# A change to a kernel

A Trainium2 kernel in Tile for eight cores. Each change is traced through the code before it is run; then its result is given, and at the end why.

## The inputs

From the reference program:

~~~python
D_MODEL = 1024
BATCH = 1
SEQ = 128
DEPTH = 1
DEC_BATCH = 1
DEC_SEQ = 1024
PAST_LEN = 128
GRID_W = 64
N_FOURIER_GROUPS = 4
FOURIER_GROUP = D_MODEL // 8
D_FOURIER = N_FOURIER_GROUPS * FOURIER_GROUP
N_HEADS = 8
QK_NOPE = D_MODEL // 16
QK_ROPE = D_MODEL // 32
V_DIM = D_MODEL // 16
Q_RANK = D_MODEL // 4
KV_RANK = D_MODEL // 8
D_ATTN = N_HEADS * V_DIM
ROPE_THETA = 10000.0
EPS = 1e-6
Q_BLOCK = 128
SPLITS = (D_FOURIER, D_FOURIER, Q_RANK, KV_RANK, QK_ROPE, D_ATTN, D_MODEL, D_MODEL)
D_IN = 2 * D_FOURIER + Q_RANK + KV_RANK + QK_ROPE + D_ATTN + 2 * D_MODEL
kernel_name = 'fnet_mla_gated_hybrid_dit_step'
_drawn_inputs = setup_float32
def setup_float32(seed: int = 0) -> dict:
    key = jax.random.key(0)
    ks = jax.random.split(key, 20)
    f32 = jnp.float32
    def nrm(k, shape, scale=1.0):
        return jax.random.normal(k, shape, dtype=f32) * scale
    return {
        'x_prompt': nrm(ks[0], (BATCH, SEQ, D_MODEL)),
        'x_sample': nrm(ks[1], (DEC_BATCH, DEC_SEQ, D_MODEL)),
        'cache_ckv': nrm(ks[2], (DEC_BATCH, DEPTH, PAST_LEN, KV_RANK)),
        'cache_krope': nrm(ks[3], (DEC_BATCH, DEPTH, PAST_LEN, QK_ROPE)),
        'c': nrm(ks[4], (DEC_BATCH, D_MODEL)),
        'c_ctx': nrm(ks[5], (D_MODEL,)),
        'w_ada': nrm(ks[6], (DEPTH, D_MODEL, 3 * D_MODEL), 0.5 * D_MODEL ** -0.5),
        'b_ada': nrm(ks[7], (DEPTH, 3 * D_MODEL), 0.02),
        'w_in': nrm(ks[8], (DEPTH, D_MODEL, D_IN), D_MODEL ** -0.5),
        'q_norm_g': 1.0 + nrm(ks[9], (DEPTH, Q_RANK), 0.02),
        'w_uq': nrm(ks[10], (DEPTH, Q_RANK, N_HEADS * (QK_NOPE + QK_ROPE)), Q_RANK ** -0.5),
        'kv_norm_g': 1.0 + nrm(ks[11], (DEPTH, KV_RANK), 0.02),
        'w_ukv': nrm(ks[12], (DEPTH, KV_RANK, N_HEADS * (QK_NOPE + V_DIM)), KV_RANK ** -0.5),
        'w_f_out': nrm(ks[13], (DEPTH, D_FOURIER, D_MODEL), D_FOURIER ** -0.5),
        'w_a_out': nrm(ks[14], (DEPTH, D_ATTN, D_MODEL), D_ATTN ** -0.5),
        'w_out': nrm(ks[15], (DEPTH, D_MODEL, D_MODEL), D_MODEL ** -0.5),
        'final_norm_g': 1.0 + nrm(ks[16], (D_MODEL,), 0.02),
    }
def setup_float32(seed=0):
    import zlib
    import numpy as np
    out = dict(_drawn_inputs(seed))
    spreads = {}
    factors = {'cache_ckv': 8.0,
     'cache_krope': 8.0,
     'q_norm_g': 8.0,
     'w_uq': 3.951,
     'final_norm_g': 2.857}
    for name, (base, spread) in spreads.items():
        noise = np.random.default_rng([zlib.crc32(name.encode()), seed]).standard_normal(out[name].shape)
        drawn = base * np.exp(spread * noise) if base else spread * noise
        out[name] = __import__('jax').numpy.asarray(drawn.astype(out[name].dtype))
    for name, factor in factors.items():
        out[name] = (out[name] * factor).astype(out[name].dtype)
    return out
def setup_inputs():
    return {k: jnp.asarray(v).astype(jnp.bfloat16) for k, v in setup_float32(0).items()}
~~~

## The kernel

This version passes the check below.

~~~python
import numpy as np
import concourse.bass as bass
import concourse.tile as tile
from concourse import mybir
from concourse.libnrt import PhysicalAddress
from concourse.kernels.custom_comms.operand import get_peer_info
ALLC = ("core_a", "core_b", "hbm")
G = [list(range(8))]
F32 = mybir.dt.float32
F16 = mybir.dt.float16
BF = mybir.dt.bfloat16
AF = mybir.ActivationFunctionType
ALU = mybir.AluOpType
EPS = 1e-6
QSCALE = 96.0 ** -0.5
def input_shard_spec():
    return {
        "x_prompt": (None, ALLC, None),
        "x_sample": (None, ALLC, None),
        "w_ada": (None, None, ALLC),
        "b_ada": (None, ALLC),
        "w_ukv": (None, None, ("core_a", "core_b")),
    }
def _tables():
    f16 = np.float16
    ident = np.eye(128)
    a = np.arange(128)
    ang = 2 * np.pi * np.outer(a, a) / 128
    tok = (a % 64) // 4
    blk = (tok[:, None] == tok[None, :]).astype(float)
    til = np.zeros((128, 128))
    til[2 * (a % 4) + a // 64, a] = 1.0
    for (d, c0, g) in ((0, 8, -1.0), (8, 0, 1.0), (16, 24, -1.0), (24, 16, 1.0)):
        for i in range(8):
            til[96 + c0 + i, d + i] = g
    cst = np.concatenate([ident, np.cos(ang), np.sin(ang), blk, til], 1).astype(f16)
    n = np.arange(1024)
    row, col = n // 64, n % 64
    inv = 10000.0 ** (-np.arange(0, 16, 2) / 16)
    ar, ac = row[:, None] * inv, col[:, None] * inv
    an = np.concatenate([ar, ar, ac, ac], -1)
    cos, sin = np.cos(an).T, np.sin(an).T
    rope = np.zeros((8, 128, 144), np.float32)
    for r in range(8):
        for p in range(2):
            t = 128 * r + 2 * np.arange(64) + p
            c0 = p * 64
            rope[r, 0:32, c0:c0 + 64] = cos[:, t]
            rope[r, 32:64, c0:c0 + 64] = sin[:, t]
        rope[r, 0:32, 128:144] = 1.0
        rope[r, 64:128] = rope[r, 0:64] * QSCALE
    loc = np.concatenate([2 * np.arange(64), 2 * np.arange(64) + 1])
    seq = np.zeros((2, 128, 2, 4, 512), f16)
    pr = np.zeros((2, 128, 2, 64), f16)
    tp = np.arange(128)
    for p in range(2):
        k = 2 * np.arange(512) + p
        for r in range(4):
            th = 2 * np.pi * ((np.outer(128 * r + loc, k)) % 1024) / 1024
            seq[p, :, 0, r] = np.cos(th)
            seq[p, :, 1, r] = -np.sin(th)
        kp = 2 * np.arange(64) + p
        th = 2 * np.pi * (np.outer(tp, kp) % 128) / 128
        pr[p, :, 0] = np.cos(th)
        pr[p, :, 1] = -np.sin(th)
    sg = np.ones((8, 128, 1), np.float32)
    sg[1::2] = -1.0
    rs = np.concatenate([rope, sg], 2)
    tab = np.concatenate([pr.reshape(2, 128, 128), seq.reshape(2, 128, 4096)], 2)
    return cst, rs, tab
def _chip(arm):
    base = arm.logical - arm.logical % 8
    cores = [PhysicalAddress(arm.pa.node_id, arm.pa.rid, pnc) for pnc in range(8)]
    return arm.logical % 8, {q.to_logical() - base: q for q in cores}
def kernel(tc, ins, outs):
    nc = tc.nc
    cst_n, rs_n, tab_n = _tables()
    cst_d = nc.inline_tensor(cst_n, name="cst_tab")
    rs_d = nc.inline_tensor(rs_n, name="rope_tab")
    tab_d = nc.inline_tensor(tab_n, name="seq_tab")
    V, A, P, T = nc.vector, nc.scalar, nc.gpsimd, nc.tensor
    from contextlib import ExitStack
    with ExitStack() as st:
        sb = st.enter_context(tc.sbuf_pool(name="sb", bufs=1))
        wk = st.enter_context(tc.sbuf_pool(name="wk", bufs=2))
        pmm = st.enter_context(tc.psum_pool(name="pmm", bufs=2))
        psm = st.enter_context(tc.psum_pool(name="psm", bufs=3))
        pst = st.enter_context(tc.psum_pool(name="pst", bufs=2))
        po = st.enter_context(tc.psum_pool(name="po", bufs=1))
        st.enter_context(tc.manual_schedule())
        def mm(dt=F32, n=512):
            return pmm.tile([128, n], dt, name="mm", tag="mm")
        def m2(dt=F32, n=512):
            return psm.tile([128, n], dt, name="m2", tag="ps")
        def pi(ap):
            return ap.rearrange("q (p i) -> q p i", p=2)
        def ip(ap):
            return ap.rearrange("q (i p) -> q p i", p=2)
        modA = sb.tile([128, 8, 6], F32, name="modA")
        ckvA = sb.tile([128, 8, 144], F16, name="ckvA")
        K = [sb.tile([128, 8, 144], F16, name=f"K{a}") for a in range(2)]
        Kc = [sb.tile([128, 128], F16, name=f"Kc{a}") for a in range(2)]
        Qs = sb.tile([128, 2, 8, 64], F16, name="Qs")
        Qp = sb.tile([128, 2, 8, 8], F16, name="Qp")
        uR = sb.tile([128, 8, 144], BF, name="uR")
        XR = sb.tile([128, 8, 144], BF, name="XR")
        H = sb.tile([128, 2, 8, 160], F16, name="H")
        Mr = sb.tile([128, 8, 144], BF, name="Mr")
        yA = [sb.tile([128, 8, 256], BF, name=f"yA{h}") for h in range(4)]
        yP = sb.tile([64, 8, 256], BF, name="yP")
        hT = H[:, 0]
        cc = st.enter_context(tc.collective(replica_groups=G, shared_outs=[modA[:], ckvA[:], K[0][0:96], K[1][0:96], Qs[0:96], Qp[0:96], uR[:], XR[:], H[:, 1], Mr[:], *[t[:] for t in yA], yP[:]], sems=17))
        S = list(cc.sems)
        def gather(out, in_, pat, a2a=False):
            s = S.pop(0)
            inc = cc.remote_dma_broadcast_einops(out, in_, remote_sem=s, **({"rearrange": pat} if a2a else {"repeat": pat}))
            cc.wait_inc(s, inc, acquire=[out])
        def to_peer(out, in_):
            s = S.pop(0)
            for arm in tc.SwitchCoreId([mybir.EngineType.Pool], n=128):
                r, chip = _chip(arm)
                i = get_peer_info(arm.pa, chip[r ^ 1])
                cc.remote_dma(out, in_, remote_sem=s, pid=i.peer_pid, routing_id=i.peer_routing_id, dma_engine_mask=i.peer_dma_mask)
                cc.wait_inc(s, bin(i.peer_dma_mask).count("1"), acquire=[out])
        def to_root(pairs, own=True):
            ss_ = [S.pop(0) for _ in pairs]
            for arm in tc.SwitchCoreId([mybir.EngineType.Pool], n=128):
                r, chip = _chip(arm)
                i = get_peer_info(arm.pa, chip[0])
                tot = sum(bin(get_peer_info(q, chip[0]).peer_dma_mask).count("1") for n, q in chip.items() if own or n)
                for s, (out, in_) in zip(ss_, pairs):
                    if own or r:
                        cc.remote_dma(out[:, r, :], in_, remote_sem=s, pid=i.peer_pid, routing_id=i.peer_routing_id, dma_engine_mask=i.peer_dma_mask)
                    if r == 0:
                        cc.wait_inc(s, tot, acquire=[out])
        hist = []
        def sync_dep(a, b):
            tc.add_manual_dep(a.ins, b.ins.name, mybir.DependencyInfo(mybir.DependencyClass.Sync, mybir.DependencyReason.DATA), reason="pace")
        def load(out, in_, lag=2, after=None):
            d = nc.sync.dma_start(out=out, in_=in_)
            if lag and len(hist) >= lag:
                sync_dep(d, hist[-lag])
            if after is not None:
                sync_dep(d, after)
            hist.append(d)
        winv = ins["w_in"][0].rearrange("(k p) n -> p k n", p=128)
        def wtile(name, n, tag=None):
            return sb.tile([128, 8, n], BF, name=name, tag=tag or name)
        xt = sb.tile([128, 1024], BF, name="xt")
        xp = sb.tile([128, 128], BF, name="xp")
        cs = sb.tile([128, 2, 8], BF, name="cs")
        wada = sb.tile([128, 8, 384], BF, name="wada", tag="wada")
        bada = sb.tile([128, 3], BF, name="bada")
        cst = sb.tile([128, 640], F16, name="cst")
        nc.scalar.dma_start(out=cs[:, 0, :], in_=ins["c"][0].rearrange("(p k) -> p k", k=8))
        nc.scalar.dma_start(out=cs[:, 1, :], in_=ins["c_ctx"].rearrange("(p k) -> p k", k=8))
        A.preload_act_table_set("natural_log_exp_and_others")
        wadav = ins["w_ada"][0].rearrange("(p k) n -> p k n", k=8)
        nc.sync.dma_start(out=wada[:, 0:4, :], in_=wadav[:, 0:4, :])
        nc.sync.dma_start(out=xp[:], in_=ins["x_prompt"][0].rearrange("t (k d) -> (t k) d", k=8))
        nc.sync.dma_start(out=xt[:], in_=ins["x_sample"][0])
        nc.sync.dma_start(out=wada[:, 4:8, :], in_=wadav[:, 4:8, :])
        nc.sync.dma_start(out=bada[:], in_=ins["b_ada"][0].rearrange("(i m) -> m i", i=3))
        nc.sync.dma_start(out=cst[:], in_=cst_d[:, :])
        ident, dftc = cst[:, 0:128], cst[:, 128:384]
        wlr = wtile("wlr", 416)
        load(wlr[:, 0:4, :], winv[:, 0:4, 1024:1440], 0)
        pid = nc.sync.partition_id()
        par = nc.sync.snap(pid % 2)
        onc = sb.tile([128, 2, 128], BF, name="onc")
        wrm = sb.tile([128, 512], BF, name="wrm")
        epsT = sb.tile([128, 1], F32, name="epsT")
        ss = sb.tile([128, 2], F32, name="ss")
        nm = sb.tile([128, 2, 5], F16, name="nm")
        Vt = sb.tile([128, 10, 2, 65], BF, name="Vt")
        V.memset(wrm[:], 1.0)
        V.memset(epsT[:], EPS)
        blk = sb.tile([128, 128], F32, name="blk")
        P.memset(blk[:], 1.0)
        for base, a, b in ((0, -8, 1), (7, 8, -1)):
            P.affine_select(blk[:].rearrange("p (g i) -> p g i", i=8), blk[:].rearrange("p (g i) -> p g i", i=8), pattern=[[a, 16], [0, 8]], compare_op=ALU.is_ge, fill=0.0, base=base, channel_multiplier=b)
        P.memset(H[:, 0, :, 144:160], 0.0)
        def warm(n):
            pw_ = po.tile([128, 512], F32, name="pwarm", tag="pr")
            for _ in range(n):
                T.matmul(pw_[:], wrm[:, 0:128], wrm[:], start=True, stop=True)
        warm(8)
        ex = sb.tile([128, 2, 8], F32, name="ex")
        A.activation(ex[:], cs[:], AF.Exp, scale=-1.0)
        V.tensor_scalar(ex[:], ex[:], 1.0, None, ALU.add)
        V.reciprocal(ex[:], ex[:])
        sc16 = sb.tile([128, 8, 2], F16, name="sc16")
        V.tensor_tensor(sc16[:].rearrange("p k c -> p c k"), ex[:], cs[:], ALU.mult)
        V.memset(onc[:, 0], 1.0 / 128)
        V.memset(onc[:, 1], 1.0 / 256)
        V.memset(nm[:], 0.0)
        P.memset(Vt[:, :, :, 64:65], 1.0)
        one2 = 2.0 ** -7 * (1 + 0x3C00 / 2.0 ** 23)
        def rows(t, v):
            ap = t[96:97] if v else t[96:128]
            if len(ap.shape) > 2:
                ap = ap.rearrange("p r c -> p (r c)") if len(ap.shape) == 3 else ap.rearrange("p a r c -> p (a r c)")
            P.memset(ap.bitcast(F32), one2 if v else 0.0)
        for t in (Qs, Qp, K[0], Kc[0], K[1], Kc[1]):
            rows(t, 0)
        for t in (K[0], Kc[0], K[1], Kc[1]):
            rows(t, 1)
        junk = sb.tile([128, 1024], BF, name="junk")
        rs = sb.tile([128, 2], F32, name="rs")
        A.activation(junk[:, 0:128], xp[:], AF.Square, accum_out=ss[:, 1:2])
        xhp = sb.tile([128, 128], F16, name="xhp")
        pss = pst.tile([128, 512], F32, name="pss", tag="s2")
        T.matmul(pss[:, 0:1], blk[:], ss[:, 1:2], start=True, stop=True)
        A.activation(junk[:], xt[:], AF.Square, accum_out=ss[:, 0:1])
        rsa = A.activation(rs[:, 0:1], ss[:, 0:1], AF.Ln, scale=1.0 / 1024, bias=epsT[:])
        A.activation(rs[:, 0:1], rs[:, 0:1], AF.Exp, scale=-0.5)
        A.activation(rs[:, 1:2], pss[:, 0:1], AF.Ln, scale=1.0 / 1024, bias=epsT[:])
        A.activation(rs[:, 1:2], rs[:, 1:2], AF.Exp, scale=-0.5)
        pa = mm()
        for kh in range(2):
            for i in range(3):
                for k in range(4 * kh, 4 * kh + 4):
                    T.matmul(pa[:, 2 * i:2 * i + 2], wada[:, k, i * 128:(i + 1) * 128], sc16[:, k, :], start=(k == 0 and i == 0), stop=(k == 7), skip_group_check=True)
            if kh == 0:
                warm(1)
        mods = sb.tile([128, 3, 2], F32, name="mods")
        madd = V.tensor_tensor(mods[:], pa[:, 0:6].rearrange("p (i c) -> p i c", c=2), bada[:].unsqueeze(2).broadcast_to([128, 3, 2]), ALU.add)
        gather(modA[:], mods[:].rearrange("p i c -> p (i c)"), "R p f -> S p R f")
        xh = sb.tile([128, 1024], F16, name="xh", tag="xh")
        for h in range(2):
            V.tensor_scalar(xh[:, 512 * h:512 * h + 512], xt[:, 512 * h:512 * h + 512], rs[:, 0:1], None, ALU.mult)
        rs_t = sb.tile([128, 145], F32, name="rs_t")
        load(wlr[:, 4:8, :], winv[:, 4:8, 1024:1440], 0, rsa)
        load(rs_t[:], rs_d[bass.ds(pid, 1)].rearrange("a p c -> (a p) c"), 0)
        rope, sg = rs_t[:, 0:144], rs_t[:, 144:145]
        kg = sb.tile([128, 3], BF, name="kg")
        nc.sync.dma_start(out=kg[:, 0:1], in_=ins["kv_norm_g"][0].rearrange("(k p) -> p k", p=128))
        nc.sync.dma_start(out=kg[:, 1:3], in_=ins["q_norm_g"][0].rearrange("(k p) -> p k", p=128))
        wuq = sb.tile([128, 2, 8, 96], BF, name="wuq")
        load(wuq[:], ins["w_uq"][0].rearrange("(k p) (h e) -> p k h e", p=128, h=8), 0)
        cch = sb.tile([128, 160], BF, name="cch")
        nc.sync.dma_start(out=cch[:, 0:128], in_=ins["cache_ckv"][0, 0])
        nc.sync.dma_start(out=cch[:, 128:160], in_=ins["cache_krope"][0, 0])
        wukv = sb.tile([128, 2, 128], BF, name="wukv")
        nc.sync.dma_start(out=wukv[:], in_=ins["w_ukv"][0].rearrange("p (a e) -> p a e", a=2))
        wu = wtile("wu", 512)
        wz = wtile("wz", 512)
        wg = [wtile(f"wg{i}", 512) for i in range(2)]
        def load_w(t, c0, lag=2, step=None, after=None, hs=(0, 1)):
            for h in hs:
                if step is None:
                    src = winv[:, :, c0 + 256 * h:c0 + 256 * h + 256]
                else:
                    src = winv[:, :, bass.ds(nc.sync.snap(par * step + c0 + 256 * h), 256)]
                load(t[:, :, 256 * h:256 * h + 256], src, lag, after)
        load_w(wz, 512, 0, 928, None, (0,))
        tab = sb.tile([128, 4224], F16, name="tab")
        tabv = tab_d[bass.ds(par, 1)].rearrange("a p c -> (a p) c")
        prt = tab[:, 0:128].rearrange("p (a b) -> p a b", a=2)
        seq = tab[:, 128:4224].rearrange("p (a b c) -> p a b c", a=2, b=4)
        wfa = sb.tile([128, 4, 1024], BF, name="wfa")
        def load_fa(name):
            nc.sync.dma_start(out=wfa[:], in_=ins[name][0].rearrange("(k p) n -> p k n", p=128))
        gB = sb.tile([128, 1024], BF, name="gB", tag="wada")
        gP = sb.tile([128, 128], BF, name="gP")
        g8 = sb.tile([8, 128], BF, name="g8")
        wo = sb.tile([128, 8, 1024], BF, name="wo")
        wov = ins["w_out"][0].rearrange("(k p) n -> p k n", p=128)
        warm(2)
        pts = []
        for h in range(2):
            pt = mm(F16, 512)
            pv = pt[:].rearrange("p (k c) -> p k c", k=4)
            pts.append(pv)
            for k in range(4):
                d0 = (2 * k + h) * 128
                T.transpose(pv[:, k, :], xh[:, d0:d0 + 128], ident)
        V.tensor_scalar(xhp[:], xp[:], rs[:, 1:2], None, ALU.mult)
        ptp = pst.tile([128, 1024], F16, name="ptp", tag="s2")
        T.transpose(ptp[:, 0:128], xhp[:], ident)
        warm(4)
        mv = modA[:].rearrange("p r (i c) -> p (r i) c", c=2)
        sc1 = sb.tile([128, 8, 2], F32, name="sc1")
        V.tensor_scalar(sc1[:], mv[:, 8:16, :], 1.0, None, ALU.add)
        tpm = sb.tile([128, 8, 16], F32, name="tpm")
        V.tensor_tensor(tpm[:], ptp[:, 0:128].rearrange("q (t k) -> q k t", k=8), sc1[:, :, 1:2].broadcast_to([128, 8, 16]), ALU.mult)
        V.tensor_tensor(hT[:, :, 128:144].rearrange("q k (p i) -> q k p i", p=2), tpm[:].rearrange("q k (i p) -> q k p i", p=2),
                        mv[:, 0:8, 1:2].unsqueeze(3).broadcast_to([128, 8, 2, 8]), ALU.add)
        for kk in range(8):
            pv = pts[kk % 2][:, kk // 2]
            if kk % 2 == 0:
                hv = V.tensor_scalar(pi(hT[:, kk, 0:128]), ip(pv), sc1[:, kk, 0:1], mv[:, kk, 0:1], ALU.mult, ALU.add)
            else:
                A.activation(pi(hT[:, kk, 0:128]), ip(pv), AF.Identity, scale=sc1[:, kk, 0:1], bias=mv[:, kk, 0:1])
        load_w(wz, 512, 0, 928, hv, (1,))
        to_peer(H[:, 1], H[:, 0])
        wr = sb.tile([128, 2, 8, 128], BF, name="wr")
        for (d, s, g) in ((96, 72, -1.0), (104, 64, 1.0), (112, 88, -1.0), (120, 80, 1.0)):
            P.tensor_scalar(wr[:, :, :, d:d + 8], wuq[:, :, :, s:s + 8], g, None, ALU.mult)
        kgf = sb.tile([128, 3], F32, name="kgf")
        wkv = sb.tile([128, 2, 2, 64], BF, name="wkv")
        wk_ap = wkv[:, 0].rearrange("c a e -> c (a e)")
        wv_ap = wkv[:, 1].rearrange("c a e -> c (a e)")
        c16 = sb.tile([128, 160], F16, name="c16")
        cT = sb.tile([128, 128], F16, name="cT")
        pl = m2()
        pk = m2()
        KO = (1, 0, 3, 2, 5, 4, 7, 6)
        for k in KO:
            for g, c0 in ((0, 256), (1, 0), (2, 128)):
                T.matmul(pl[:, 144 * g:144 * g + 144], wlr[:, k, c0:c0 + 128], hT[:, k, 0:144], start=(k == 1 and g == 0), stop=(k == 6), skip_group_check=True)
        for k in KO:
            T.matmul(pk[:, 0:144], wlr[:, k, 288:416], hT[:, k, 0:144], start=(k == 1), stop=(k == 6))
        sq = sb.tile([128, 432], BF, name="sq")
        A.activation(sq[:, 144:432], pl[:, 144:432], AF.Square)
        A.activation(sq[:, 0:144], pl[:, 0:144], AF.Square)
        krs = sb.tile([32, 144], F16, name="krs")
        kr0 = sb.tile([128, 144], F16, name="kr0")
        kt1 = sb.tile([32, 144], F32, name="kt1")
        kt2 = sb.tile([32, 144], F32, name="kt2")
        V.tensor_copy(kr0[96:128], pk[96:128, 0:144])
        V.tensor_copy(kgf[:], kg[:])
        V.tensor_copy(wr[:, :, :, 0:96], wuq[:])
        V.tensor_copy(c16[:], cch[:])
        V.tensor_tensor(kt1[:], pk[96:128, 0:144], rope[0:32, :], ALU.mult)
        uS = sb.tile([128, 4, 2, 144], BF, name="uS")
        def u_part(h):
            pu = mm()
            for t in range(2):
                g = 2 * h + t
                for k in range(8):
                    T.matmul(pu[:, t * 144:(t + 1) * 144], wu[:, k, g * 128:(g + 1) * 128], hT[:, k, 0:144], start=(k == 0), stop=(k == 7))
            return pu
        def u_evac(h, pu):
            A.copy(uS[:, 2 * h:2 * h + 2, 0, :], pu[:, 0:288].rearrange("p (a c) -> p a c", a=2))
            P.tensor_copy(uS[:, 2 * h:2 * h + 2, 1, :], uS[:, 2 * h:2 * h + 2, 0, :])
        pn = pst.tile([128, 512], F32, name="pn", tag="s2")
        pn2 = mm()
        pr_ = pst.tile([128, 512], F32, name="pr_", tag="s2")
        T.matmul(pn[:, 144:288], onc[:, 1], sq[:, 144:288], start=True, stop=False)
        T.matmul(pn[:, 144:288], onc[:, 1], sq[:, 288:432], start=False, stop=True)
        T.matmul(pn2[:, 0:144], onc[:, 0], sq[:, 0:144], start=True, stop=True)
        T.matmul(pr_[0:32, 0:144], cst[96:128, 512:544], kr0[96:128], start=True, stop=True)
        pc = mm(F16, 256)
        T.transpose(pc[:, 0:128], c16[:, 0:128], ident)
        T.transpose(pc[0:32, 128:256], c16[:, 128:160], ident)
        rl = sb.tile([128, 288], F32, name="rl")
        A.activation(rl[:, 144:288], pn[:, 144:288], AF.Ln, bias=epsT[:])
        A.activation(rl[:, 144:288], rl[:, 144:288], AF.Exp, scale=-0.5)
        A.activation(rl[:, 0:144], pn2[:, 0:144], AF.Ln, bias=epsT[:])
        A.activation(rl[:, 0:144], rl[:, 0:144], AF.Exp, scale=-0.5)
        A.preload_act_table_set("exp_and_others")
        warm(1)
        ckvn = sb.tile([128, 144], F16, name="ckvn")
        cqn = sb.tile([128, 2, 144], F16, name="cqn")
        for t in range(2):
            V.scalar_tensor_tensor(cqn[:, t, :], pl[:, 144 * (t + 1):144 * (t + 2)], kgf[:, t + 1:t + 2], rl[:, 144:288], ALU.mult, ALU.mult)
        kvn = V.scalar_tensor_tensor(ckvn[:], pl[:, 0:144], kgf[:, 0:1], rl[:, 0:144], ALU.mult, ALU.mult)
        V.tensor_tensor(kt2[:], pr_[0:32, 0:144], rope[32:64, :], ALU.mult)
        V.tensor_tensor(krs[:], kt1[:], kt2[:], ALU.add)
        V.tensor_copy(cT[:], pc[:, 0:128])
        for a in range(2):
            A.copy(Kc[a][64:96, :], pc[0:32, 128:256])
        load_w(wu, 0, 0, None, kvn, (0,))
        load(gB[:], ins["final_norm_g"][:].unsqueeze(0).broadcast_to([128, 1024]), 0, kvn)
        V.tensor_copy(wkv[:].rearrange("c t a e -> c a t e"), wukv[:].rearrange("c a (t e) -> c a t e", t=2))
        gather(ckvA[:], ckvn[:], "R q c -> S q R c")
        gather(K[0][64:96], krs[:], "R q c -> S q R c")
        gather(K[1][64:96], krs[:], "R q c -> S q R c")
        qs = sb.tile([96, 8, 2, 64], F16, name="qs")
        qsp = sb.tile([96, 8, 2, 8], F16, name="qsp")
        def sp(ap):
            return ap[:, :, 0:128].rearrange("q a (p i) -> q a p i", p=2)
        def prm(ap):
            return ap[:, :, 128:144].rearrange("q a (p i) -> q a p i", p=2)
        pqs = []
        for j in range(4):
            pq = mm() if j == 0 else (pst.tile([128, 512], F32, name="pq", tag="s2") if j < 3 else m2())
            for a in range(2):
                for k in range(2):
                    T.matmul(pq[:, a * 144:(a + 1) * 144], wr[:, k, 2 * j + a, :], cqn[:, k, :], start=(k == 0), stop=(k == 1))
            pqs.append(pq[:, 0:288].rearrange("p (a c) -> p a c", a=2))
        qts = [sb.tile([128, 2, 144], F16, name=f"qt{j}") for j in range(4)]
        qt2 = [sb.tile([96, 2, 144], F16, name=f"qu{j}") for j in range(4)]
        def q_mult(j):
            V.tensor_tensor(qts[j][64:128], pqs[j][64:128], rope[64:128, :].unsqueeze(1).broadcast_to([64, 2, 144]), ALU.mult)
        qlast = [None]
        def q_rest(j):
            qo = qs[:, 2 * j:2 * j + 2].rearrange("q p a i -> q a p i")
            qpo = qsp[:, 2 * j:2 * j + 2].rearrange("q p a i -> q a p i")
            (V.tensor_copy if j == 3 else A.copy)(qt2[j][64:96], qts[j][96:128])
            A.activation(qo[0:64], sp(pqs[j][0:64]), AF.Copy, scale=QSCALE)
            A.activation(qpo[0:64], prm(pqs[j][0:64]), AF.Copy, scale=QSCALE)
            qlast[:] = [V.tensor_tensor(qo[64:96], sp(qts[j][64:96]), sp(qt2[j][64:96]), ALU.add)]
            P.tensor_tensor(qpo[64:96], prm(qts[j][64:96]), prm(qt2[j][64:96]), ALU.add)
        q_mult(0)
        for j in range(4):
            if j < 3:
                q_mult(j + 1)
            q_rest(j)
        load_w(wu, 0, 0, None, qlast[0], (1,))
        load_w(wg[0], 1952, 0, 1024, qlast[0], (0,))
        load_w(wg[0], 1952, 2, 1024, None, (1,))
        load_w(wg[1], 2464, 2, 1024)
        for (c0, c1) in ((0, 2176), (2176, 4224)):
            load(tab[:, c0:c1], tabv[:, c0:c1])
        with tc.If(par == 0) as cmp:
            load_fa("w_f_out")
        with cmp.Else():
            load_fa("w_a_out")
        xp2 = sb.tile([128, 128], BF, name="xp2")
        for e in range(2):
            load(xp2[64 * e:64 * e + 64, :], ins["x_prompt"][0].rearrange("t (k e d) -> e t k d", k=4, e=2)[e], 0)
        load(g8[:], ins["final_norm_g"].rearrange("(k d) -> k d", k=8))
        for h in range(4):
            load(wo[:, 2 * h:2 * h + 2, :], wov[:, 2 * h:2 * h + 2, :], 3)
        gather(Qs[0:96], qs[:], "R q S a i -> S q a R i", a2a=True)
        gather(Qp[0:96], qsp[:], "R q S a i -> S q a R i", a2a=True)
        blk2 = sb.tile([128, 128], F32, name="blk2")
        gBc = sb.tile([128, 8, 128], F16, name="gBc", tag="gBc")
        gPc = sb.tile([128, 8], F32, name="gPc")
        gRow = sb.tile([128, 1024], F16, name="gRow", tag="xh")
        sz = sb.tile([128, 4, 2, 144], BF, name="sz")
        tg = sb.tile([128, 8, 2, 144], F16, name="tg")
        hx = [H[:, :, k, 0:144] for k in range(8)]
        def fillers():
            for g in range(4):
                pz = mm()
                for k in range(8):
                    T.matmul(pz[:, 0:288], wz[:, k, g * 128:(g + 1) * 128], hx[k], start=(k == 0), stop=(k == 7))
                tz = wk.tile([128, 288], F32, name="tz")
                A.activation(tz[:], pz[:, 0:288], AF.Tanh, scale=0.5)
                zc = wk.tile([128, 288], BF, name="zc")
                A.copy(zc[:], pz[:, 0:288])
                P.tensor_scalar(tz[:], tz[:], 1.0, None, ALU.add)
                P.tensor_tensor(sz[:, g].rearrange("p o c -> p (o c)"), tz[:], zc[:], ALU.mult)
                yield
            for g in range(8):
                pg = mm()
                for k in range(8):
                    T.matmul(pg[:, 0:288], wg[g // 4][:, k, (g % 4) * 128:(g % 4 + 1) * 128], hx[k], start=(k == 0), stop=(k == 7))
                A.activation(tg[:, g].rearrange("p o c -> p (o c)"), pg[:, 0:288], AF.Tanh, scale=0.5)
                yield
        fl = fillers()
        def fill(n=1):
            for _ in range(n):
                next(fl, None)
        fill(1)
        pkc = m2()
        T.matmul(pkc[:, 0:128], wk_ap, cT[:], start=True, stop=True)
        V.tensor_copy(Kc[0][0:64, :], pkc[0:64, 0:128])
        V.tensor_copy(Kc[1][0:64, :], pkc[64:128, 0:128])
        fill(1)
        ckf = ckvA[:].rearrange("c r i -> c (r i)")
        for n in range(3):
            pkk = m2()
            T.matmul(pkk[:, 0:384], wk_ap, ckf[:, n * 384:(n + 1) * 384], start=True, stop=True)
            for a in range(2):
                dst, src = K[a][0:64].rearrange("c r i -> c (r i)")[:, n * 384:(n + 1) * 384], pkk[64 * a:64 * a + 64, 0:384]
                (A.copy if n == 1 else V.tensor_copy)(dst, src)
        cp = sb.tile([128, 8, 8, 2], F16, name="cp")
        kp = [sb.tile([128, 8, 8, 2], F16, name=f"kp{a}") for a in range(2)]
        V.tensor_copy(cp[:], ckvA[:, :, 128:144].rearrange("c r (p i) -> c r i p", p=2))
        for a in range(2):
            P.tensor_copy(kp[a][:], K[a][:, :, 128:144].rearrange("c r (p i) -> c r i p", p=2))
        fill(1)
        vs = [ckvA[:, r, 0:128] for r in range(8)] + [cT[:], cp[:].rearrange("c r i p -> c (r i p)")]
        for n in range(0, 10, 4):
            pvv = m2()
            m = min(4, 10 - n)
            for t in range(m):
                T.matmul(pvv[:, t * 128:(t + 1) * 128], vs[n + t], wv_ap, start=True, stop=True)
            (V.tensor_copy if n == 4 else A.copy)(Vt[:, n:n + m, :, 0:64], pvv[:, 0:m * 128].rearrange("p (t a e) -> p t a e", t=m, a=2))
        fill(1)
        Xs = sb.tile([128, 8, 144], BF, name="Xs")
        Xv = Xs[:].rearrange("c (i b) (o t) -> c i b o t", b=2, o=2)
        on = sb.tile([128, 4, 2, 64], F16, name="on")
        onp = sb.tile([64, 2, 64], F16, name="onp")
        QA = [Qs[:, a].rearrange("q r i -> q (r i)") for a in range(2)]
        QP = [Qp[:, a].rearrange("q r i -> q (r i)") for a in range(2)]
        mxs = sb.tile([128, 2, 4, 3], F32, name="mxs")
        KP = [kp[a][:].rearrange("c r i p -> c (r i p)") for a in range(2)]
        UN = [(a, f) for a in range(2) for f in range(2)]
        AX = mybir.AxisListType.X
        def max_step(u, s):
            a, f = UN[u]
            ps = m2()
            if s == 0:
                for t in range(2):
                    q0 = (2 * f + t) * 128
                    T.matmul(ps[:, t * 128:(t + 1) * 128], QA[a][:, q0:q0 + 128], Kc[a][:], start=True, stop=True)
                if f == 0:
                    T.matmul(ps[0:64, 256:384], QP[a][:], KP[a], start=True, stop=True)
                V.tensor_reduce(mxs[:, a, 2 * f:2 * f + 2, 2:3], ps[:, 0:256].rearrange("p (t k) -> p t k", t=2), AX, ALU.max)
                if f == 0:
                    V.tensor_reduce(nm[0:64, a, 4:5], ps[0:64, 256:384], AX, ALU.max, negate=True)
            else:
                t, n = 2 * f + (s - 1) // 2, (s - 1) % 2
                T.matmul(ps[:], QA[a][:, t * 128:(t + 1) * 128], K[a][:, 4 * n:4 * n + 4, 0:128], start=True, stop=True)
                V.tensor_reduce(mxs[:, a, t, n:n + 1], ps[:], AX, ALU.max)
                if s == 4:
                    V.tensor_reduce(nm[:, a, 2 * f:2 * f + 2], mxs[:, a, 2 * f:2 * f + 2, :], AX, ALU.max, negate=True)
        def row(u):
            a, f = UN[u]
            prow = m2(F16, 384)
            for t in range(2):
                T.transpose(prow[0:1, t * 128:(t + 1) * 128], nm[:, a, 2 * f + t:2 * f + t + 1], ident)
            if f == 0:
                T.transpose(prow[0:1, 256:384], nm[:, a, 4:5], ident)
            A.copy(QA[a][96:97, 256 * f:256 * f + 256], prow[0:1, 0:256])
            if f == 0:
                A.copy(QP[a][96:97], prow[0:1, 256:320])
        pov = [None, None]
        pes = {}
        def s_step(u, s):
            a, f = UN[u]
            if f == 0 and s == 0:
                pov[a] = po.tile([128, 5, 65], F32, name="pov", tag="pr")
            pe = wk.tile([128, 512], BF, name="pe", bufs=4)
            s2 = pst.tile([128, 512], F32, name="s2", tag="s2")
            q = QA[a][:, 256 * f:256 * f + 256]
            if s < 4:
                n = 512
                for j in range(2):
                    T.matmul(s2[:, 256 * j:256 * j + 256], K[a][:, 2 * s + j, 0:128], q, start=True, stop=True)
            else:
                n = 256 if f else 320
                T.matmul(s2[:, 0:256], Kc[a][:], q, start=True, stop=True)
                if f == 0:
                    T.matmul(s2[:, 256:320], KP[a], QP[a], start=True, stop=True)
            A.activation(pe[:, 0:n], s2[:, 0:n], AF.Exp)
            pes[u, s] = pe
        def p_v(u, s):
            a, f = UN[u]
            pe = pes.pop((u, s))
            for j in range(2 if s < 4 else 1):
                kt = 2 * s + j
                for t in range(2):
                    T.matmul(pov[a][:, 2 * f + t, :], pe[:, 256 * j + t * 128:256 * j + (t + 1) * 128], Vt[:, kt, a, :], start=(u % 2 == 0 and kt == 0 and t == 0), stop=(kt == 8), skip_group_check=True)
            if s == 4 and f == 0:
                T.matmul(pov[a][0:64, 4, :], pe[:, 256:320], Vt[:, 9, a, :], start=False, stop=True, skip_group_check=True)
        def norm_o(a):
            rc = wk.tile([128, 5], F32, name="rc")
            p_ = pov[a]
            V.reciprocal(rc[:, 0:4].unsqueeze(2), p_[:, 0:4, 64:65])
            V.reciprocal(rc[0:64, 4:5], p_[0:64, 4, 64:65])
            V.scalar_tensor_tensor(on[:, :, a, :], p_[:, 0:4, 0:64], 0.5, rc[:, 0:4].unsqueeze(2).broadcast_to([128, 4, 64]), ALU.mult, ALU.mult)
            V.tensor_scalar(onp[:, a, :], p_[0:64, 4, 0:64], rc[0:64, 4:5], 0.5, ALU.mult, ALU.mult)
        uc = sb.tile([128, 4, 128], F16, name="uc")
        up = sb.tile([128, 8, 8, 2], F16, name="up")
        ud = sb.tile([128, 5, 256], F16, name="ud")
        def dft_c(n, m):
            pd = mm()
            for t in range(m):
                l = uc[:, n + t] if n + t < 4 else up[:].rearrange("c r i p -> c (r i p)")
                T.matmul(pd[:, t * 256:(t + 1) * 256], l, dftc, start=True, stop=True)
            V.tensor_copy(ud[:, n:n + m, :], pd[:, 0:m * 256].rearrange("p (t f) -> p t f", t=m))
        def g_row(h):
            pg = mm()
            for k in range(4):
                T.matmul(pg[:, k * 128:(k + 1) * 128], gBc[:, 4 * h + k, :], ident, start=True, stop=True)
            A.copy(gRow[:, 512 * h:512 * h + 512], pg[:])
        wog = sb.tile([128, 8, 1024], BF, name="wog")
        def w_gate(k):
            V.tensor_tensor(wog[:, k, :], wo[:, k, :], gRow[:], ALU.mult)
        scl = 0.5 / float(np.sqrt(1024 * 128.0))
        pfs = []
        def pf_part(cs2):
            if cs2 == 0:
                pfs.append(m2())
            for r in range(4):
                T.matmul(pfs[0][:], ud[:, r, cs2 * 128:(cs2 + 1) * 128], seq[:, cs2, r, :], start=(cs2 == 0 and r == 0), stop=(cs2 == 1 and r == 3))
        def pf_out():
            A.activation(Xv[:, :, 0, :, 0:64], pfs[0][:].rearrange("c (i o t) -> c i o t", i=4, o=2), AF.Copy, scale=scl)
            pfp = m2()
            for cs2 in range(2):
                T.matmul(pfp[:, 0:64], ud[:, 4, cs2 * 128:(cs2 + 1) * 128], prt[:, cs2, :], start=(cs2 == 0), stop=(cs2 == 1))
            A.activation(Xv[:, :, 0, :, 64:72], pfp[:, 0:64].rearrange("c (i o t) -> c i o t", i=4, o=2), AF.Copy, scale=0.5 / 128.0)
        steps = [(u, s) for u in range(4) for s in range(5)]
        EX, LAG, PV = {}, 7, 2
        for i in range(21 + LAG + PV):
            if i < 20:
                max_step(*steps[i])
            elif i < 23:
                dft_c(*((0, 2), (2, 2), (4, 1))[i - 20])
            elif i in (23, 27):
                fill()
            elif i in (24, 25):
                pf_part(i - 24)
            elif i == 26:
                pf_out()
            if i in (1, 3):
                u_evac(i // 2, u_part(i // 2))
            if i == 3:
                gather(uR[:], uS[:].rearrange("c g p i -> c (g p) i"), "R c S i -> S c R i", a2a=True)
            if i == 4:
                P.tensor_scalar(gBc[:], mv[:, 16:24, 0:1].broadcast_to([128, 8, 128]), 0.5, None, ALU.mult)
                P.tensor_copy(blk2[:], cst[:, 384:512])
                P.tensor_scalar(gPc[:], mv[:, 16:24, 1], 0.5, None, ALU.mult)
            if i == 5:
                fill()
            if i == 8:
                P.tensor_scalar(uc[:], uR[:, 4:8, 0:128], sg[:, 0:1], None, ALU.mult)
                P.tensor_tensor(uc[:], uc[:], uR[:, 0:4, 0:128], ALU.add)
                P.tensor_copy(up[:], uR[:, :, 128:144].rearrange("c r (p i) -> c r i p", p=2))
            if i in (19, 21):
                g_row((i - 19) // 2)
            if 20 < i < 29:
                w_gate(i - 21)
            if i - 6 in (0, 5, 10, 15):
                row((i - 6) // 5)
            if 0 <= i - LAG < 20:
                s_step(*steps[i - LAG])
            j = i - LAG - PV - (i > 18)
            if i != 19 and 0 <= j < 20:
                p_v(*steps[j])
                if j == 9:
                    norm_o(0)
        norm_o(1)
        fill(1)
        pA = m2(F16, 576)
        for t in range(4):
            T.transpose(pA[:, t * 128:(t + 1) * 128], on[:, t].rearrange("q a e -> q (a e)"), ident)
        T.transpose(pA[:, 512:576], onp[:].rearrange("q a e -> q (a e)"), ident[0:64, 0:64])
        pAs = pA[:, 0:512].rearrange("c (i o t) -> c i o t", i=4, o=2)
        pAp = pA[:, 512:576].rearrange("c (i o t) -> c i o t", i=4, o=2)
        for o in range(2):
            V.tensor_copy(Xv[:, :, 1, o, 0:64], pAs[:, :, 1 - o, :])
            V.tensor_copy(Xv[:, :, 1, o, 64:72], pAp[:, :, 1 - o, :])
        gather(XR[:], Xs[:], "R c S i -> S c R i", a2a=True)
        fill(100)
        pgp = mm()
        T.matmul(pgp[:, 0:128], cst[0:8, 512:640], g8[:], start=True, stop=True)
        A.copy(gP[:], pgp[:, 0:128])
        A.preload_act_table_set("natural_log_exp_and_others")
        Xm = sb.tile([128, 4, 2, 144], BF, name="Xm")
        M = sb.tile([128, 2, 8, 144], BF, name="M")
        mg = sb.tile([128, 8, 128], BF, name="mg")
        mgp = sb.tile([128, 8, 16], BF, name="mgp")
        def mg_add(k):
            V.tensor_tensor(mg[:, k:k + 2].rearrange("c k (i p) -> c k p i", p=2), M[:, 0, k:k + 2, 0:128].rearrange("c k (p i) -> c k p i", p=2),
                            Mr[:, k:k + 2, 0:128].rearrange("c k (p i) -> c k p i", p=2), ALU.add)
        def mgp_add(k):
            P.tensor_tensor(mgp[:, k:k + 4], M[:, 0, k:k + 4, 128:144], Mr[:, k:k + 4, 128:144], ALU.add)
        for o in range(2):
            for c0, n, t0 in ((0, 64, 0), (128, 8, 64)):
                V.tensor_tensor(Xm[:, :, o, c0:c0 + 2 * n].rearrange("c g (p i) -> c g p i", p=2),
                                XR[:, :, o * 72 + t0:o * 72 + t0 + n].rearrange("c (g p) i -> c g p i", p=2),
                                sz[:, :, o, c0:c0 + 2 * n].rearrange("c g (p i) -> c g p i", p=2), ALU.mult)
        for n in range(8):
            py = mm() if n % 2 else pst.tile([128, 512], F32, name="py", tag="s2")
            for k in range(4):
                T.matmul(py[:, 0:288], wfa[:, k, n * 128:(n + 1) * 128], Xm[:, k].rearrange("c o t -> c (o t)"), start=(k == 0), stop=(k == 3))
            V.scalar_tensor_tensor(M[:, :, n, :], tg[:, n], 1.0, py[:, 0:288].rearrange("p (o c) -> p o c", o=2), ALU.add, ALU.mult)
            if n % 4 == 3:
                to_peer(Mr[:, n - 3:n + 1], M[:, 1, n - 3:n + 1])
            if n == 6:
                mg_add(0)
        pws = [m2(), m2()]
        for h in range(2):
            T.matmul(pws[h][:], ident, xt[:, 512 * h:512 * h + 512], start=True, stop=False)
        mgp_add(0)
        mg_add(2)
        mgp_add(4)
        mg_add(4)
        mg_add(6)
        oP = sb.tile([128, 2, 16, 4], F16, name="oP")
        s3 = sb.tile([128, 4], F32, name="s3")
        r3 = sb.tile([128, 4], F32, name="r3")
        pp = po.tile([128, 8, 16], F32, name="pp", tag="pr")
        def w_main(kh, h, k0=None, k1=None):
            for k in range(4 * kh if k0 is None else k0, 4 * kh + 4 if k1 is None else k1):
                T.matmul(pws[h][:], mg[:, k, :], wog[:, k, 512 * h:512 * h + 512], start=False, stop=(k == 7))
        def w_prompt(kh):
            for n in range(8):
                for k in range(4 * kh, 4 * kh + 4):
                    T.matmul(pp[:, n, :], wo[:, k, n * 128:(n + 1) * 128], mgp[:, k, :], start=(k == 0 and n == 0), stop=(k == 7), skip_group_check=True)
        po2 = pst.tile([128, 1024], F16, name="po2", tag="s2")
        ps3 = pst.tile([128, 512], F32, name="ps3", tag="s2")
        ttp = sb.tile([128, 128], F32, name="ttp")
        yp = sb.tile([128, 128], BF, name="yp")
        yt = sb.tile([128, 1024], BF, name="yt", tag="gBc")
        ys = [yt[:, 256 * h:256 * h + 256] for h in range(4)]
        for h in range(2):
            w_main(0, h)
        w_prompt(0)
        w_prompt(1)
        for e in range(2):
            V.tensor_tensor(oP[:, e].rearrange("q (i p) k -> q k p i", p=2), pp[:].rearrange("q (k e) (p i) -> e q k p i", e=2, p=2)[e],
                            gPc[:].rearrange("q (k e) -> e q k", e=2)[e].unsqueeze(2).unsqueeze(3).broadcast_to([128, 4, 2, 8]), ALU.mult)
        w_main(1, 0, 4, 6)
        T.transpose(po2[:, 0:128], oP[:].rearrange("q e t k -> q (e t k)"), ident)
        V.tensor_tensor(ttp[:], po2[:, 0:128], xp2[:], ALU.add)
        A.activation(junk[:, 0:128], ttp[:], AF.Square, accum_out=s3[:, 3:4])
        w_main(1, 0, 6, 8)
        w_main(1, 1, 4, 5)
        T.matmul(ps3[:, 0:1], blk2[:], s3[:, 3:4], start=True, stop=True)
        w_main(1, 1, 5, 8)
        pso = m2(F16, 256)
        T.transpose(pso[:, 0:128], cp[:].rearrange("c r i p -> c (r i p)"), ident)
        T.transpose(pso[:, 128:160], kp[0][64:96].rearrange("c r i p -> c (r i p)"), ident[64:96, 64:96])
        sto = sb.tile([128, 160], BF, name="sto")
        V.tensor_copy(sto[:], pso[:, 0:160])
        nc.sync.dma_start(out=outs[2][0, 0], in_=sto[:, 0:128])
        nc.sync.dma_start(out=outs[3][0, 0], in_=sto[:, 128:160])
        A.activation(r3[:, 2:3], ps3[:, 0:1], AF.Ln, scale=1.0 / 1024, bias=epsT[:])
        A.activation(r3[:, 3:4], r3[:, 2:3], AF.Exp, scale=-0.5)
        A.activation(junk[:, 0:512], pws[0][:], AF.Square, accum_out=s3[:, 0:1])
        V.scalar_tensor_tensor(yp[:], ttp[:], r3[:, 3:4], gP[:], ALU.mult, ALU.mult)
        to_root([(yP[:, :, 128 * e:128 * e + 128], yp[64 * e:64 * e + 64, :]) for e in range(2)])
        P.tensor_scalar(r3[:, 0:1], s3[:, 0:1], 1.0 / 1024, EPS, ALU.mult, ALU.add)
        A.activation(junk[:, 512:1024], pws[1][:], AF.Square, accum_out=s3[:, 1:2])
        A.activation(r3[:, 1:2], s3[:, 1:2], AF.Ln, scale=1.0 / 1024, bias=r3[:, 0:1])
        A.activation(r3[:, 1:2], r3[:, 1:2], AF.Exp, scale=-0.5)
        for h in range(4):
            c0 = 256 * (h % 2)
            V.scalar_tensor_tensor(ys[h], pws[h // 2][:, c0:c0 + 256], r3[:, 1:2], gB[:, 256 * h:256 * h + 256], ALU.mult, ALU.mult)
        to_root([(yA[h][:], ys[h]) for h in range(4)], False)
        o1 = outs[1][0].rearrange("(r t) d -> t r d", r=8)
        with tc.If(pid == 0):
            nc.sync.dma_start(out=outs[0][0].rearrange("(r t) (k d) -> (t k) r d", r=8, k=4), in_=yP[:])
            nc.sync.dma_start(out=o1[:, 0, :], in_=yt[:])
            for h in range(4):
                nc.sync.dma_start(out=o1[:, 1:8, 256 * h:256 * h + 256], in_=yA[h][:, 1:8, :])
~~~

## The check

Each version is built for the chip and then run in the instruction-level simulator with its race detector on. The run must end, and the outputs must be finite and agree with the reference within bounds. A version can fail by a data race, a semaphore race, a deadlock, NaN or inf, wrong values, a read of memory that it has not written, or a refusal by the build. The simulator fills memory that was never written with NaN and refuses most reads of bytes that still belong to an earlier tile. Tile gives a tile its slot at its first write; tiles of one tag take their slots in the order in which the code first writes them, while other ready work may be reordered; a deadlock over slots is found when the kernel is built.

## Change 1, to the kernel above

~~~diff
--- before.py
+++ after.py
@@ -556,7 +556,7 @@
                 T.matmul(pd[:, t * 256:(t + 1) * 256], l, dftc, start=True, stop=True)
             V.tensor_copy(ud[:, n:n + m, :], pd[:, 0:m * 256].rearrange("p (t f) -> p t f", t=m))
         def g_row(h):
-            pg = mm()
+            pg = m2() if h else mm()
             for k in range(4):
                 T.matmul(pg[:, k * 128:(k + 1) * 128], gBc[:, 4 * h + k, :], ident, start=True, stop=True)
             A.copy(gRow[:, 512 * h:512 * h + 512], pg[:])
@@ -696,29 +696,30 @@
         w_main(1, 1, 4, 5)
         T.matmul(ps3[:, 0:1], blk2[:], s3[:, 3:4], start=True, stop=True)
         w_main(1, 1, 5, 8)
+        A.activation(junk[:, 0:512], pws[0][:], AF.Square, accum_out=s3[:, 0:1])
+        V.scalar_tensor_tensor(yp[:], ttp[:], r3[:, 3:4], gP[:], ALU.mult, ALU.mult)
+        A.activation(r3[:, 2:3], ps3[:, 0:1], AF.Ln, scale=1.0 / 1024, bias=epsT[:])
+        A.activation(r3[:, 3:4], r3[:, 2:3], AF.Exp, scale=-0.5)
+        V.tensor_scalar(r3[:, 0:1], s3[:, 0:1], 1.0 / 1024, EPS, ALU.mult, ALU.add)
+        to_root([(yP[:, :, 128 * e:128 * e + 128], yp[64 * e:64 * e + 64, :]) for e in range(2)])
+        A.activation(junk[:, 512:1024], pws[1][:], AF.Square, accum_out=s3[:, 1:2])
+        A.activation(r3[:, 1:2], s3[:, 1:2], AF.Ln, scale=1.0 / 1024, bias=r3[:, 0:1])
+        A.activation(r3[:, 1:2], r3[:, 1:2], AF.Exp, scale=-0.5)
         pso = m2(F16, 256)
         T.transpose(pso[:, 0:128], cp[:].rearrange("c r i p -> c (r i p)"), ident)
         T.transpose(pso[:, 128:160], kp[0][64:96].rearrange("c r i p -> c (r i p)"), ident[64:96, 64:96])
         sto = sb.tile([128, 160], BF, name="sto")
+        for h in range(4):
+            c0 = 256 * (h % 2)
+            V.scalar_tensor_tensor(ys[h], pws[h // 2][:, c0:c0 + 256], r3[:, 1:2], gB[:, 256 * h:256 * h + 256], ALU.mult, ALU.mult)
         V.tensor_copy(sto[:], pso[:, 0:160])
         nc.sync.dma_start(out=outs[2][0, 0], in_=sto[:, 0:128])
         nc.sync.dma_start(out=outs[3][0, 0], in_=sto[:, 128:160])
-        A.activation(r3[:, 2:3], ps3[:, 0:1], AF.Ln, scale=1.0 / 1024, bias=epsT[:])
-        A.activation(r3[:, 3:4], r3[:, 2:3], AF.Exp, scale=-0.5)
-        A.activation(junk[:, 0:512], pws[0][:], AF.Square, accum_out=s3[:, 0:1])
-        V.scalar_tensor_tensor(yp[:], ttp[:], r3[:, 3:4], gP[:], ALU.mult, ALU.mult)
-        to_root([(yP[:, :, 128 * e:128 * e + 128], yp[64 * e:64 * e + 64, :]) for e in range(2)])
-        P.tensor_scalar(r3[:, 0:1], s3[:, 0:1], 1.0 / 1024, EPS, ALU.mult, ALU.add)
-        A.activation(junk[:, 512:1024], pws[1][:], AF.Square, accum_out=s3[:, 1:2])
-        A.activation(r3[:, 1:2], s3[:, 1:2], AF.Ln, scale=1.0 / 1024, bias=r3[:, 0:1])
-        A.activation(r3[:, 1:2], r3[:, 1:2], AF.Exp, scale=-0.5)
-        for h in range(4):
-            c0 = 256 * (h % 2)
-            V.scalar_tensor_tensor(ys[h], pws[h // 2][:, c0:c0 + 256], r3[:, 1:2], gB[:, 256 * h:256 * h + 256], ALU.mult, ALU.mult)
         to_root([(yA[h][:], ys[h]) for h in range(4)], False)
         o1 = outs[1][0].rearrange("(r t) d -> t r d", r=8)
         with tc.If(pid == 0):
             nc.sync.dma_start(out=outs[0][0].rearrange("(r t) (k d) -> (t k) r d", r=8, k=4), in_=yP[:])
-            nc.sync.dma_start(out=o1[:, 0, :], in_=yt[:])
+            for h in range(2):
+                nc.sync.dma_start(out=o1[:, 0, 512 * h:512 * h + 512], in_=yt[:, 512 * h:512 * h + 512])
             for h in range(4):
                 nc.sync.dma_start(out=o1[:, 1:8, 256 * h:256 * h + 256], in_=yA[h][:, 1:8, :])
~~~

### Trace

1. Hunks in order.
   - `g_row(h)`: for h=1 the [128, 512] F32 tile moves from tag "mm" (pool `pmm`, 2 slots) to tag "ps" (pool `psm`, 3 slots).
   - Tail: the r3/yp/yA chain moves above `pso`. The `yp` multiply now comes before the Ln and Exp that use `r3[:, 2:3]` and `r3[:, 3:4]`. `r3[:, 0:1]` moves from `P.tensor_scalar` to `V.tensor_scalar`.
   - The four `ys` multiplies come before `V.tensor_copy(sto...)`, and the two `sto` stores come after them.
   - Output: the single `o1[:, 0, :]` store becomes two stores of 512 columns.

2. `g_row` slots. It is called at i=19 (h=0, `mm`) and i=21 (h=1, `m2`). Tag "ps" users near there: `max_step` ends at i=19, `row(3)` takes one at i=21 after `g_row(1)`, and `pfs` takes one at i=24. Does any holder stay open? Each `max_step` tile is drained by its `V.tensor_reduce`, and the `g_row` tile by `A.copy(gRow[:, 512:1024], pg[:])`. The `row(3)` tile is drained by `A.copy(QA...)`. None waits on a later tile of the tag, so the ring of 3 turns. A [128, 512] F32 tile is 2048 bytes, one bank, the same as other `m2()` tiles. On "mm" one user fewer changes only the rotation. Closed by that `A.copy`.

3. `gRow` consumers. `w_gate(0)` at i=21 reads all of `gRow`, issued after `g_row(1)` in the same trip. The order of the lines is unchanged, so it reads both halves after they are written.

4. Tail, in new order. The first added line, `A.activation(junk[:, 0:512], pws[0][:], AF.Square, accum_out=s3[:, 0:1])`, reads `pws[0]`. That group ended with `w_main(1, 0, 6, 8)`, where k=7 carries stop. `junk[:, 0:128]` was last written by the earlier Square on the same engine, and nothing reads it. Closed.

5. Next line: `V.scalar_tensor_tensor(yp[:], ttp[:], r3[:, 3:4], gP[:], ALU.mult, ALU.mult)`. Who wrote `r3[:, 3:4]`? The tile is created by `r3 = sb.tile([128, 4], F32, name="r3")`. The name is used nowhere before the tail. Writers in the new version are, in code order:
   - `A.activation(r3[:, 2:3], ps3...)`, after this line;
   - `A.activation(r3[:, 3:4], r3[:, 2:3], AF.Exp, scale=-0.5)`, after this line;
   - `V.tensor_scalar(r3[:, 0:1], ...)`, after this line;
   - the two `r3[:, 1:2]` activations, after this line.

   So no write of any column precedes the read. Could another tile supply the bytes? `r3` has its own tag in `sb` with bufs=1, so nothing else writes under that name. The earlier `rs` is a different tile.

6. Could the dependency tracking turn the order round? Dependencies follow the order of accesses in the code: a read traced before a write makes that write wait for the read (write after read), not the reverse. `tc.manual_schedule()` is entered as well. The Exp therefore follows the multiply, and the operand is unwritten. As a tile gets its slot at its first write, the read comes even before `r3` holds a slot. The fill of unwritten memory is NaN, so had the read been allowed, `yp` would be NaN and would travel through `to_root` to `outs[0]`. The read comes first.

7. Remaining tail. `V.tensor_scalar(r3[:, 0:1], s3[:, 0:1], 1.0 / 1024, EPS, ...)` has SBUF operands on VectorE, which is legal. `s3[:, 0:1]` is written by step 4's Square, and its reader is the later Ln's bias. The final Exp gives `r3[:, 1:2]` before the four `ys` multiplies. These are in order.

8. `pso` and `sto`. `pso` is the third live "ps" tile beside `pws[0]` and `pws[1]`, so it fits 3 slots. Its transposes precede the copy to `sto`, which precedes the two stores. Closed by `V.tensor_copy(sto[:], pso[:, 0:160])`.

9. Output split. h=0 covers columns 0 to 511 and h=1 covers 512 to 1023, so both halves of `yt` are stored once. All four `ys` slices are written before.

10. Weighing. The pool move, engine move and store split close. The `yp` multiply reads `r3[:, 3:4]` ahead of every write of that column, on every core and every schedule. The forecast is a failure as a read of never-written memory. NaN in the prompt output is the consequence behind it, and a refusal by the build over a tile without a slot is the lesser alternative.

Verdict before the run: it reads memory that it has not written, or goes out of bounds (chance of passing: 2 in 100).

### Result

The version read memory that it had not written, or went out of bounds.

~~~text
concourse.bass_interp.WorkerFailure: Worker process crashed during simulation: 1 (exit code 1), 2 (exit code 1), 5 (exit code 1), 6 (exit code 1), 7 (exit code 1), 8 (exit code 1)
Worker 1 raised RuntimeError: Attempt to read data for sbuf tensor r3_1884 (id: 139) accessed memory that's uninitialized
(The other workers' errors are in this exception's `raised`, and on stderr.)
~~~

## Trying a fix

Step 5 of the trace found this fault: `r3_1884` in the message is the tile `r3`, and the `yp` multiply reads `r3[:, 3:4]` before any write of `r3`. A repair must put that multiply after the Exp that writes column 3 and before the `to_root` that sends `yp`.

~~~diff
--- before.py
+++ after.py
@@ -698,7 +698,7 @@
         w_main(1, 1, 5, 8)
         A.activation(junk[:, 0:512], pws[0][:], AF.Square, accum_out=s3[:, 0:1])
-        V.scalar_tensor_tensor(yp[:], ttp[:], r3[:, 3:4], gP[:], ALU.mult, ALU.mult)
         A.activation(r3[:, 2:3], ps3[:, 0:1], AF.Ln, scale=1.0 / 1024, bias=epsT[:])
         A.activation(r3[:, 3:4], r3[:, 2:3], AF.Exp, scale=-0.5)
+        V.scalar_tensor_tensor(yp[:], ttp[:], r3[:, 3:4], gP[:], ALU.mult, ALU.mult)
         V.tensor_scalar(r3[:, 0:1], s3[:, 0:1], 1.0 / 1024, EPS, ALU.mult, ALU.add)
         to_root([(yP[:, :, 128 * e:128 * e + 128], yp[64 * e:64 * e + 64, :]) for e in range(2)])
~~~

The multiply now follows the Ln and the Exp in code order, so its operand is written and Tile makes VectorE wait for ScalarE. `yp` is still complete before both sends. No tile or semaphore slot is added, and `pws[0]`, `pws[1]` and `pso` fill the three slots of tag "ps". What remains is a second fault hidden behind the first, in the moved `g_row` tile or the split store; both traced clean, so a pass is likely. Chance of passing: 92 in 100.

The patched version passed the check.

The run confirms that the multiply, placed below the Exp, reads a written column; the patched version was not run on a chip. The patch cures the fault and keeps the rest of the change. On VectorE the multiply, with its wait for the Exp, now stands ahead of `V.tensor_scalar(r3[:, 0:1], ...)`; below that line and above `to_root` was another place. No run tested the `g_row` move or the split store alone.

## Why change 1 failed

Dependencies follow trace order: a write placed below a read can only be made to wait for it, so nothing makes the read wait for its intended producer. The rule is Tile's, and the run is consistent with it. In the kernel before the change the multiply stood after both activations. The version was not run on a chip; by the code it would scale the prompt rows by whatever `r3[:, 3:4]` held.

The trace in hindsight. The forecast was right, and by the real cause. Steps 5 and 6 decided it.

Two steps misstate a detail, without effect on the verdict. Step 1 says that the whole r3/yp/yA chain moves above `pso`, but the four `ys` multiplies stand below the transposes into `pso`, and the `yA` send keeps its place. Step 7 gives the later Ln's bias as the reader of `s3[:, 0:1]`; that column is read by `V.tensor_scalar(r3[:, 0:1], s3[:, 0:1], ...)`, and the bias is `r3[:, 0:1]`.

Step 10's lesser alternative of a refusal by the build did not come about, since the version was built and the simulator stopped at the read. The run does not settle step 6's remark that the read comes before `r3` holds a slot.

The closings of steps 2, 7, 8 and 9 on `g_row`, the move to VectorE, `pso` and the split store are consistent with the patched version, which keeps all of those edits.

To carry over. When dependent operations are reordered, list for each read whose order against its producer may have changed the lines that write the bytes it reads, and confirm that they still stand above the read; a dependency tracker that follows trace order cannot restore a producer placed below its consumer.
